# A change to a kernel

A Trainium2 kernel in Tile. Each change is traced through the code before it is run; then its result is given, and at the end why.

## The inputs

From the reference program:

~~~python
D_MODEL = 1024
BATCH = 1
SEQ = 512
DEPTH = 1
D_MIX = D_MODEL
W_CONF = D_MIX // 4
W_POOL = D_MIX // 4
W_SCONV = D_MIX // 4
W_ATTN = D_MIX - W_CONF - W_POOL - W_SCONV
CONF_WIDTH = 31
POOL_WINDOWS = (2, 4, 8, 16)
POOL_GROUP = W_POOL // len(POOL_WINDOWS)
SCONV_WIDTH = 3
ATTN_HEAD_DIM = 64
ATTN_HEADS = W_ATTN // ATTN_HEAD_DIM
ATTN_BLOCK = 128
SPLIT_SIZES = (W_CONF, W_CONF, W_POOL, W_SCONV, W_SCONV, W_SCONV, W_ATTN, W_ATTN, W_ATTN)
D_IN = sum(SPLIT_SIZES)
PEER_HEADS = 8
PEER_NKEYS = 128
PEER_EXPERTS = PEER_NKEYS * PEER_NKEYS
PEER_DKEY = 256
PEER_TOPK = 16
PEER_CHUNK = 128
DEEPNORM_ALPHA = (2 * DEPTH) ** 0.25
DEEPNORM_BETA = (8 * DEPTH) ** -0.25
LN_EPS = 1e-5
kernel_name = "hybrid_headgroup_peer_deepnorm"
_first_inputs = setup_inputs
_narrow_inputs = setup_inputs
~~~

The reference program's inputs, by name, type and shape:

~~~text
x: float32 [1, 512, 1024]
w_in: float32 [1, 1024, 2304]
conv_a_w: float32 [1, 31, 256]
conv_a_b: float32 [1, 256]
norm_a_g: float32 [1, 256]
norm_a_b: float32 [1, 256]
pool_w: float32 [1, 4, 64, 64]
pool_scale: float32 [1, 256]
conv_c_w: float32 [1, 3, 256]
w_out: float32 [1, 1024, 1024]
ln1_g: float32 [1, 1024]
ln1_b: float32 [1, 1024]
peer_wq: float32 [1, 1024, 2048]
peer_keys: float32 [1, 8, 2, 128, 128]
peer_u: float32 [1, 16384, 1024]
peer_v: float32 [1, 16384, 1024]
ln2_g: float32 [1, 1024]
ln2_b: float32 [1, 1024]
~~~

## The kernel

This version passes the check below. Parts that the changes do not touch are left out, as marked.

~~~python
from collections import deque
from contextlib import ExitStack
import numpy as np
import concourse.bass as bass
import concourse.tile as tile
from concourse import mybir
from concourse._compat import with_exitstack
F32 = mybir.dt.float32
FR = mybir.dt.float32r
F16 = mybir.dt.float16
BF = mybir.dt.bfloat16
I32 = mybir.dt.int32
U32 = mybir.dt.uint32
AF = mybir.ActivationFunctionType
OP = mybir.AluOpType
AX = mybir.AxisListType
PSUM = bass.MemoryType.PSUM
ALPHA = 2.0 ** 0.25
EPS = 1e-5
NEG = -1e30
T = 512
D = 1024
NI = 128
NB = T // 128
NH = 8
TOPK = 16
WINDOWS = (2, 4, 8, 16)
ROWLEN = [TOPK // (a + 1) for a in range(TOPK)]
START = np.concatenate([[0], np.cumsum(ROWLEN)[:-1]]).astype(np.float32)
NCAND = int(sum(ROWLEN))
ROWGROUPS = []
for _a in range(TOPK):
    if ROWGROUPS and ROWGROUPS[-1][2] == ROWLEN[_a]:
# ... lines 34 to 57 stand in the diff
    ntri = -(p[:, None] >= p[None, :]).astype(np.float32)
    mneg = (p[:, None] >= p[None, :]).astype(np.float32) * np.float32(NEG)
    nones = -np.ones((128, 128), np.float32)
    mean = np.full((128, 128), 1.0 / 256, np.float32)
    icnt = np.zeros((128, 2, 16), np.float32)
    for c in range(2):
        for h in range(2):
# ... lines 65 to 71 left out
    parts = dict(ident=ident, ntri=ntri, mneg=mneg, nones=nones, mean=mean, icnt=icnt.reshape(128, 32),
                 dstart=dstart, start=start, rank=rank, iota=iota)
    where, o = {}, 0
    for k, a in parts.items():
        where[k] = (o, a.shape[1])
        o += a.shape[1]
    return np.ascontiguousarray(np.concatenate(list(parts.values()), axis=1)), where
CST, WHERE = constants()
# ... lines 80 to 88 stand in the diff
    wts = ctx.enter_context(tc.tile_pool(name="wts", bufs=1))
    xtp = ctx.enter_context(tc.tile_pool(name="xtp", bufs=1))
    psw = ctx.enter_context(tc.tile_pool(name="psw", bufs=2, space=PSUM))
    dram = ctx.enter_context(tc.tile_pool(name="dram", bufs=1, space=bass.MemoryType.DRAM))
    def copy_act(o, i, scale=1.0):
        return act.activation(o, i, AF.Copy, scale=scale)
    def sub(o, a, b, eng=dve):
        eng.tensor_tensor(out=o, in0=a, in1=b, op=OP.subtract)
    def split(raw, hi, lo, eng=dve):
        copy_act(hi, raw)
        sub(lo, raw, hi.bitcast(F32), eng)
    def load_raw(src):
        raw = wts.tile([128, 8, 128], F32, name="wraw", bufs=3)
        sp.dma_start(raw, src)
        return raw
    def split_w(raw, eng=dve, where=wts, bufs=2):
        hi = where.tile([128, 8, 128], FR, name="whi", bufs=bufs)
        lo = where.tile([128, 8, 128], FR, name="wlo", bufs=bufs)
        split(raw, hi, lo, eng)
        return hi, lo
    def three_pass(ps, lhs, rhs, start, stop):
        (lh, ll), (rh, rl) = lhs, rhs
        pe.matmul(ps, lh, rh, start=start, stop=False)
        pe.matmul(ps, lh, rl, start=False, stop=False)
        pe.matmul(ps, ll, rh, start=False, stop=stop)
    def mm8(ps, w, xs, cols, ks=range(8)):
        for k in ks:
            three_pass(ps, (w[0][:, k, :], w[1][:, k, :]), (xs[0][:, k, cols], xs[1][:, k, cols]), k == 0, k == 7)
    ident = const.tile([128, 128], F32, name="ident")
    iota = const.tile([128, 128, 4], F16, name="iota")
    eps = const.tile([128, 1], F32, name="eps")
    one = const.tile([128, 1], F32, name="one")
    startc = const.tile([128, TOPK, TOPK], F16, name="startc")
    rankc = const.tile([128, TOPK, TOPK], F16, name="rankc")
    dstart = const.tile([128, TOPK], F32, name="dstart")
    i1T = const.tile([128, ND], F16, name="i1T")
# ... lines 125 to 137 stand in the diff
        fps = mixps.enter_context(tc.tile_pool(name="mps", bufs=1, space=PSUM))
        xh = mx.tile([128, 8, T], FR, name="bigh")
        xl = mx.tile([128, 8, T], FR, name="bigl")
        order = [2, 0, 12, 14, 16, 17, 3, 1, 13, 15, 4, 5, 10, 6, 11, 7, 8, 9]
        raws, splits = {}, {}
        def fetch(i):
            if i < len(order):
                raws[i] = load_raw(w_in[order[i]])
        def ready(i, eng=pool):
            if i in raws:
                splits[i] = split_w(raws.pop(i), eng)
        def ready_halves(i, eng):
            raw = raws.pop(i)
            splits[i] = [wts.tile([128, 8, 128], FR, name=n, bufs=2) for n in ("whi", "wlo")]
            for k in (slice(0, 4), slice(4, 8)):
                split(raw[:, k], *(t[:, k] for t in splits[i]), eng)
        xr = mx.tile([128, 8, T], F32, name="wo")
        def load_x(k):
            sp.dma_start(xr[:, k, :], xT[:, k, :])
        def split_x(k):
            split(xr[:, k, :], xh[:, k, :], xl[:, k, :])
        zero = mx.tile([128, T], BF, name="sp", bufs=1)
        dve.memset(zero, 0.0)
        wps = psw.tile([128, T], F32, name="w")
# ... lines 162 to 175 left out
        sp.dma_start(cva, conv_a)
        va = mx.tile([128, 4, 2], F32, name="va")
        sp.dma_start(va, vec_a)
        cs = mx.tile([128, NCS], F32, name="cs")
        sp.dma_start(cs, cst[:, :NCS])
        cs2 = mx.tile([128, CST.shape[1] - NCS], F32, name="ab", bufs=1)
        sp.dma_start(cs2, cst[:, NCS:])
        cvc = mx.tile([128, 2, 3], F32, name="cvc")
        sp.dma_start(cvc, conv_c)
        pw = mx.tile([128, 2, 128], F32, name="pw")
        pool.memset(pw, 0.0)
        for g in range(4):
            h = 64 * (g % 2)
            sp.dma_start(pw[h:h + 64, g // 2, h:h + 64], pool_w[g])
# ... lines 190 to 194 left out
        dve.tensor_copy(ident, cut("ident"))
        identb = mx.tile([128, 128], BF, name="identb")
        dve.tensor_copy(identb, cut("ident"))
        mneg = mx.tile([128, 128], BF, name="mneg")
# ... lines 199 to 203 left out
        ntri, nones, meanm = cut("ntri"), cut("nones"), cut("mean")
        tri = [mx.tile([128, 128], FR, name=n) for n in ("trir", "onesr")]
# ... lines 206 to 208 left out
        fills = deque()
        def soon(n, h):
            fills.insert(n, lambda: attn_p(h))
        def fill(n):
            for _ in range(n):
                if fills:
                    fills.popleft()()
        step = [0]
        begun = {}
        def begin(i):
            last = i == len(order) - 1
            ps = psw.tile([128, T], F32, name="w") if last else fps.tile([128, T], F32, name="b", bufs=3)
            mm8(ps, splits.pop(i), (xh, xl), slice(0, T))
            begun[i] = ps
        def project(n, consume):
# ... lines 224 to 227 left out
            ps = begun.pop(i)
# ... lines 229 to 238 left out
        def put(n, dst, c, scale=1.0):
            project(n, lambda ps: copy_act(dst[:, c, :], ps, scale=scale))
        def put_v(n, c):
            vT = mx.tile([128, T], F32, name="sg", bufs=2)
            project(n, lambda ps: copy_act(vT, ps))
# ... lines 244 to 249 left out
        OFF = [0, 512, 1024, 896]
        NK = [512, 384, 256, 128]
# ... lines 252 to 267 left out
        def attn_p(h):
            z, ab = att[h]
            s = mx.tile([128, 1280], F32, name="sp", bufs=1)
            dve.scalar_tensor_tensor(s, z[:, :1280], 0.0, ab, op0=OP.max, op1=OP.add)
            hi = mx.tile([128, 1280 - 128], FR, name="sh", bufs=1)
            lo = mx.tile([128, 1280 - 128], FR, name="ab", bufs=1)
# ... lines 274 to 279 left out
        def attn_s(h):
            z, s, hi, lo = att[h]
            for b in range(NB):
                for j in range(b, NB):
                    zb, cc = z[:, OFF[b] + 128 * (j - b):OFF[b] + NK[b]], slice(OFF[j], OFF[j] + NK[j])
                    last = j == NB - 1
# ... lines 286 to 348 left out
        def pool_in(n, c):
# ... lines 350 to 362 left out
            every = slice(0, 128)
# ... lines 364 to 391 left out
        for hf in range(2):
# ... lines 393 to 418 left out
        pm = fps.tile([128, T], F32, name="b", bufs=3)
# ... lines 420 to 422 left out
        for c in range(2):
            sub(hA[:, c, :], hA[:, c, :], pm)
            act.activation(sq[c], hA[:, c, :], AF.Square)
        ysp, wsp = {}, {}
        def y_split(k, y, hi, lo, eng=dve):
            copy_act(hi, y)
            sub(lo, y, hi.bitcast(F32), eng)
            ysp[k] = (hi, lo)
        def wo_split(k, eng=dve):
            raw = wo[0][:, k:k + 2, :]
            tiles = [wts.tile([128, 8, 128], FR, name=n, bufs=2).rearrange("p a c -> p (a c)").rearrange(
                "p (k c) -> p k c", k=2) for n in ("whi", "wlo")]
            split(raw, *tiles, eng)
            for i in range(2):
                wsp[k + i] = [t[:, i, :] for t in tiles]
        short_out(0, 0)
        attn_o(3)
        ylo = mx.tile([128, 2, T], FR, name="sh", bufs=1)
        for c in range(2):
            y_split(6 + c, qT[:, c, :], mx.tile([128, T], FR, name="pp", bufs=2), ylo[:, c, :], pool)
# ... lines 443 to 445 left out
        pv = fps.tile([128, T], F32, name="b", bufs=3)
# ... lines 447 to 449 left out
        act.activation(rs, pv, AF.Sqrt, bias=eps)
        dve.reciprocal(rs, rs)
        short_out(0, 1)
        yh = mx.tile([128, 8, T], FR, name="bigh")
        ylo = mx.tile([128, 2, T], FR, name="ua")
# ... lines 455 to 457 left out
        for c in range(2):
            dve.tensor_tensor(out=hA[:, c, :], in0=hA[:, c, :], in1=rs, op=OP.mult)
            act.activation(hA[:, c, :], hA[:, c, :], AF.Silu, bias=va[:, 2, c:c + 1], scale=va[:, 1, c:c + 1])
        mixps.close()
        fps = qctx.enter_context(tc.tile_pool(name="fps", bufs=1, space=PSUM))
        xb = mx.tile([128, 4, D], F32, name="bigl")
        lnr = [mx.tile([128, D], F32, name=n, bufs=1) for n in ("ab", "sp")]
        for b in range(NB):
            sp.dma_start(xb[:, b, :], x[128 * b:128 * b + 128, :])
        for i in range(2):
            sp.dma_start(lnr[i], ln[i:i + 1, :].to_broadcast([128, D]))
        hps = [0, 1]
        hraw = {h: load_raw(wq[h]) for h in (0, 1, 2)}
        hw = {}
        korder = (6, 7, 2, 3, 4, 5, 0, 1)
        first = [fps.tile([128, 512], F32, name="b", bufs=6) for _ in range(NB)]
        def mix_first(k):
            for b in range(NB):
                s = slice(128 * b, 128 * b + 128)
                three_pass(first[b], [y[:, s] for y in ysp[k]], wsp[k], k == korder[0], k == korder[-1])
        st = [mx.tile([128, 2, 6], F32, name="st", bufs=4) for _ in range(NB)]
        def add_half(b, hf, ps):
            cc = slice(512 * hf, 512 * hf + 512)
            r = xb[:, b, cc]
            dve.scalar_tensor_tensor(r, r, ALPHA, ps, op0=OP.mult, op1=OP.add)
            dve.bn_stats(st[b][:, hf, :], r)
# ... lines 484 to 490 left out
        for c in range(2):
            y_split(c, hA[:, c, :], yh[:, 4 + c, :], mx.tile([128, T], FR, name="sg", bufs=2))
# ... lines 493 to 495 left out
        wh = mx.tile([128, 8, 512], FR, name="kvh")
        wl = mx.tile([128, 8, 512], FR, name="wo")
        for k in (6, 2, 4, 0):
            split(wo[1][:, k:k + 2, :], wh[:, k:k + 2, :], wl[:, k:k + 2, :], dve if k in (6, 2) else pool)
        for h in hps:
            hw[h] = split_w(hraw[h], pool)
# ... lines 502 to 504 left out
        def mix_second(b):
            s = slice(128 * b, 128 * b + 128)
            ps = fps.tile([128, 512], F32, name="b", bufs=6)
            for i, k in enumerate(korder):
                three_pass(ps, [y[:, s] for y in ysp[k]], (wh[:, k, :], wl[:, k, :]), i == 0, i == 7)
            add_half(b, 1, ps)
            mvs[b] = mx.tile([128, 2], F32, name="mv", bufs=2)
            dve.bn_aggr(mvs[b], st[b].rearrange("p a b -> p (a b)"))
        def mix_norm(b):
            r, mv = xb[:, b, :], mvs.pop(b)
            sd = mx.tile([128, 1], F32, name="sd", bufs=2)
# ... lines 516 to 522 stand in the diff
            x1 = x1t.pop(b)
            for q in range(2):
                ps = fps.tile([128, 4, 128], F32, name="b", bufs=6)
# ... lines 526 to 542 stand in the diff
            mix_second(b)
            turn_x(b - 1)
            mix_norm(b)
        for h in hps:
            q_half(h, 0)
# ... lines 548 to 553 stand in the diff
        while ucount[0] <= min(b, NI - 1):
            uraw[ucount[0]] = load_raw(uT[ucount[0]])
            ucount[0] += 1
    def u_split(b, eng=dve, *where):
        while ucount[1] <= min(b, NI - 1):
# ... lines 559 to 565 stand in the diff
                gl[b] = ring[:, SG + b, :]
            else:
                gl[b] = mp.tile([128, ND], F32, name="gl", bufs=2)
            act.activation(gl[b], ps, AF.Gelu_apprx_tanh)
    def h_psum():
# ... lines 571 to 581 stand in the diff
    def ramp_owed(n):
        while n and ramp[2]:
            ramp_split()
# ... lines 585 to 591 stand in the diff
            if k == 0:
                ramp[1] = h_psum()
            h_part(b, ramp[1], [k])
            ramp[0] += 1
            if k == 7 and b not in extra:
                ramp[2] += 1
                if not keep:
                    ramp_owed(9)
    with ExitStack() as rctx:
        rt = rctx.enter_context(tc.tile_pool(name="rt", bufs=1, side="right"))
        keys = {}
        def keys_load(hp):
            if hp < 16:
                keys[hp] = rt.tile([128, 128], F32, name="keys", bufs=3)
                sp.dma_start(keys[hp], keysT[:, hp, :])
        for hp in range(3):
            keys_load(hp)
        bsA = rt.tile([128, NB, NH, TOPK], F32, name="bsA")
        i1A = rt.tile([128, NB, NH, TOPK], F32, name="i1A")
        i2A = rt.tile([128, NB, NH, TOPK], F32, name="i2A")
        pkz = [rt.tile([128, NB, TOPK + 1], F32, name=f"pkz{i}") for i in range(2)]
        i2z = [rt.tile([128, NB, TOPK + 1], F32, name=f"i2z{i}") for i in range(2)]
        for t in pkz + i2z:
            pool.memset(t[:, :, 0:1], 0.0)
        tops = {}
        def scores(hp, q):
            ps = fps.tile([128, NB, 128], F32, name="b", bufs=6)
            for b in range(NB):
                pe.matmul(ps[:, b, :], q[:, 128 * b:128 * b + 128], keys[hp], start=True, stop=True)
# ... lines 621 to 628 stand in the diff
                s8 = slice(8 * r8, 8 * r8 + 8)
                for b in range(NB):
                    dve.max(val[:, b, s8], src[:, b, :])
                for b in range(NB):
                    dve.max_index(idx[:, b, s8], val[:, b, s8], src[:, b, :])
                if r8 == 0:
                    for b in range(NB):
                        dve.match_replace(src[:, b, :], val[:, b, s8], src[:, b, :], -3e38)
        def route_a(hp, sc):
            h, half = divmod(hp, 2)
            if half == 0:
                tops[h] = (rt.tile([128, 2, NB, TOPK], F32, name="s_top", bufs=2),
                           rt.tile([128, 2, NB, TOPK], U32, name="i_top", bufs=2))
            s_top, i_top = tops[h]
            top16(s_top[:, half], i_top[:, half], sc)
            if half == 0:
                pool.tensor_scalar(pkz[h % 2][:, :, 1:], i_top[:, 0], 64.0, None, op0=OP.mult)
            else:
                pool.tensor_copy(i2z[h % 2][:, :, 1:], i_top[:, 1])
        def route_b(h):
            s_top, i_top = tops.pop(h)
            dl = rt.tile([128, 2, NB, TOPK], F32, name="dl", bufs=2)
            cand = rt.tile([128, NB, NCAND], F32, name="cand", bufs=2)
            for a, n, m in ROWGROUPS:
                s0 = int(START[a])
                pool.tensor_tensor(
                    out=cand[:, :, s0:s0 + n * m].rearrange("p t (a b) -> p t a b", a=n),
                    in0=s_top[:, 0, :, a:a + n][:, :, :, None].to_broadcast([128, NB, n, m]),
                    in1=s_top[:, 1, :, None, :m].to_broadcast([128, NB, n, m]), op=OP.add)
            for i, z in enumerate((pkz[h % 2], i2z[h % 2])):
                pool.tensor_tensor(out=dl[:, i], in0=z[:, :, 1:], in1=z[:, :, :TOPK], op=OP.subtract)
            pool.tensor_tensor(out=dl[:, 0], in0=dl[:, 0], in1=dstart[:, None, :].to_broadcast([128, NB, TOPK]), op=OP.add)
            return dl, cand
        def lookup(val, table, delta, dt=F32):
            ge = rt.tile([128, NB, TOPK, TOPK], F16, name="ge", bufs=2)
            dve.tensor_tensor(out=ge, in0=val[:, :, None, :].to_broadcast([128, NB, TOPK, TOPK]),
                              in1=table[:, None].to_broadcast([128, NB, TOPK, TOPK]), op=OP.is_ge)
            pr = rt.tile([128, NB, TOPK, TOPK], dt, name="pr", bufs=2)
            pool.tensor_tensor(out=pr, in0=ge, in1=delta[:, :, :, None].to_broadcast([128, NB, TOPK, TOPK]), op=OP.mult)
            return pr
        def add_up(dst, pr):
            with nc.allow_low_precision(reason="whole numbers below 2**14"):
                dve.tensor_reduce(out=dst, in_=pr.rearrange("p t a s -> p t s a"), axis=AX.X, op=OP.add)
        def add_half(dst, pr):
            n = TOPK // 2
            while n:
                o = pr[:, :, :n] if n > 1 else dst[:, :, None]
                dve.tensor_tensor(out=o, in0=pr[:, :, :n], in1=pr[:, :, n:2 * n], op=OP.add)
                n //= 2
        def route_c(h, dl, cand):
            pos = rt.tile([128, NB, TOPK], U32, name="pos", bufs=2)
            top16(bsA[:, :, h, :], pos, cand)
            pf = rt.tile([128, NB, TOPK], F16, name="pf", bufs=2)
            dve.tensor_copy(pf, pos)
            return dl, pf, lookup(pf, startc, dl[:, 0])
        def route_d(h, dl, pf, pr):
            pki = rt.tile([128, NB, TOPK], I32, name="pki", bufs=2)
            add_up(pki, pr)
            sti = rt.tile([128, NB, TOPK], I32, name="sti", bufs=2)
            dve.tensor_scalar(sti, pki, 63, None, op0=OP.bitwise_and)
            i1i = rt.tile([128, NB, TOPK], I32, name="i1i", bufs=2)
            dve.tensor_scalar(i1i, pki, 6, None, op0=OP.logical_shift_right)
            bf = rt.tile([128, NB, TOPK], F16, name="bf", bufs=2)
            sub(bf, pf, sti)
# ... lines 693 to 695 left out
            add_half(i2A[:, :, h, :], pr)
        def wq_load(hp):
            if hp < 16:
                hraw[hp] = load_raw(wq[hp])
        def wq_split(hp):
            if hp < 16:
# ... lines 702 to 709 stand in the diff
            if hp >= 14:
                extra.add(ucount[1])
                ramp_split(rt, 3)
            if hp < 16:
                ramp_fill(RFILL)
# ... lines 715 to 721 stand in the diff
        wq_load(3)
        wq_load(4)
        for hp in hps:
            sc[hp] = scores(hp, qs.pop(hp))
        wq_split(3)
        ramp_split()
        route_a(0, sc.pop(0))
        for hp in range(2, 17):
# ... lines 730 to 737 left out
            route_a(hp - 1, sc.pop(hp - 1))
            if hp < 16:
                sc[hp] = scores(hp, q)
# ... lines 741 to 745 left out
            else:
                h = hp // 2
                if h > 1:
                    route_e(h - 2, state.pop(h - 2))
                state[h - 1] = route_c(h - 1, *state[h - 1])
        ramp_fill(TFILL[0], True)
        gm = rt.tile([128, NB, 128], F32, name="sc", bufs=3)
        gh = gm.rearrange("p t (h k) -> p (t h) k", h=NH)
        bsv = bsA.rearrange("p t h k -> p (t h) k")
        every = [128, NB * NH, TOPK]
        sm = rt.tile([128, NB * NH], F32, name="sm")
        i1v = i1A.rearrange("p t h k -> p t (h k)")
        i2v = i2A.rearrange("p t h k -> p t (h k)")
        def turn(src):
            ps = fps.tile([128, T], F32, name="b", bufs=6)
            for b in range(SPT // 128, NB):
                pe.transpose(ps[:, 128 * b:128 * b + 128], src[:, b, :], ident)
            return ps[:, SPT:]
# ... lines 764 to 766 left out
        route_e(6, state.pop(6))
        sub(gh, bsv, bsv[:, :, 0:1].to_broadcast(every))
# ... lines 769 to 772 left out
        dve.tensor_reduce(out=sm, in_=gh, axis=AX.X, op=OP.add)
        dve.reciprocal(sm, sm)
        dve.tensor_tensor(out=gh, in0=gh, in1=sm[:, :, None].to_broadcast(every), op=OP.mult)
        ramp_owed(1)
        copy_act(i1T, turn(i1v))
        route_e(7, state.pop(7))
        gps = turn(gm)
        gf = rt.tile([128, NB, 128], F32, name="sc", bufs=3).rearrange("p t n -> p (t n)")[:, :ND]
        copy_act(gf, gps, scale=GSCALE)
        copy_act(gTh, gf)
        sub(gTl, gf, gTh)
        ramp_fill(TFILL[3], True)
# ... lines 785 to 800 stand in the diff
            return t[:, s].rearrange("p (g f) -> p g f", f=4)[:, :, None, :]
        B = where.tile([128, n4, 128, 4], F16, name="ohB", bufs=bufs)
        A = where.tile([128, n4, SG, 4], F16, name="ohA", bufs=bufs)
        Ag = where.tile([128, n4, 2 * SG, 4], F16, name="ohAg", bufs=bufs)
        every = [128, n4, SG, 4]
# ... lines 806 to 818 stand in the diff
            slot = (SG * q + i) % RB
# ... lines 820 to 847 stand in the diff
            vraw[b] = load_raw(v[128 * b:128 * b + 128, :].rearrange("p (a c) -> p a c", a=8))
    def v_split(b, eng=dve):
        if b < NI:
            if b < NI - 1:
                vh, vl = [mp2.tile([128, D], FR, name=n, bufs=2) for n in ("vh", "vl")]
            else:
                vh, vl = [wts.tile([128, 8, 128], FR, name=n, bufs=2).rearrange("p a c -> p (a c)") for n in ("whi", "wlo")]
            split(vraw.pop(b).rearrange("p a c -> p (a c)"), vh, vl, eng)
            vsp[b] = (vh, vl)
    def a_mul(b):
        if b < NI:
            af[b] = mp2.tile([128, ND], F32, name="af", bufs=2)
            dve.scalar_tensor_tensor(af[b], gl.pop(b), 1.0 / GSCALE, ring[:, b % RB, :], op0=OP.mult, op1=OP.mult)
    def a_high(b):
        if b < NI:
            A2[b] = mp2.tile([128, 2 * ND], FR, name="A2", bufs=2)
            copy_act(A2[b][:, :ND], af[b])
# ... lines 865 to 883 stand in the diff
            if tg == NG - 3:
# ... lines 885 to 1088 stand in the diff
    finish_d(t1, (0,))
    finish_r(t2)
    finish_c(t2)
def layout(inp):
    g = {k: np.asarray(a) for k, a in inp.items()}
    x = g["x"][0]
    r = {}
# ... lines 1096 to 1104 left out
    r["ln"] = np.concatenate([g[n] for n in ("ln1_g", "ln1_b", "ln2_g", "ln2_b")])
    r["wq"] = g["peer_wq"][0].reshape(8, 128, 16, 128).transpose(2, 1, 0, 3)
    r["keysT"] = g["peer_keys"][0].reshape(16, 128, 128).transpose(2, 0, 1)
    r["uT"] = g["peer_u"][0].reshape(128, 128, 8, 128).transpose(0, 3, 2, 1)
# ... lines 1109 to 1111 left out
def kernel(**inputs):
# ... lines 1113 to 1116 left out
    args = [nc.dram_tensor(f"in_{n}", a.shape, mybir.dt.from_np(a.dtype), kind="ExternalInput").ap()
            for n, a in arrays.items()]
    args.append(nc.dram_tensor("out_0", (T, D), F32, kind="ExternalOutput").ap())
# ... lines 1120 to 1122 left out
    return r.results[0]["out_0"].reshape(1, T, D)
~~~

## The check

Each version is built for the chip and then run in the instruction-level simulator with its race detector on. The run must end, and the outputs must be finite and agree with the reference within bounds. A version can fail by a data race, a semaphore race, a deadlock, NaN or inf, wrong values, a read of memory that it has not written, or a refusal by the build. The simulator fills memory that was never written with NaN and refuses most reads of bytes that still belong to an earlier tile. Tile gives a tile its slot at its first write; tiles of one tag take their slots in the order in which the code first writes them, while other ready work may be reordered; a deadlock over slots is found when the kernel is built.

## Change 1, to the kernel above

~~~diff
--- before.py
+++ after.py
@@ -34,24 +34,25 @@
         ROWGROUPS[-1][1] += 1
     else:
         ROWGROUPS.append([_a, 1, ROWLEN[_a]])
-SPT = 128
+SPT = 256
+NU = SPT // 128
 ND = T - SPT
 GSCALE = 4096.0
 SG = 32
 TG = 512 // SG
 NG = ND // TG
 NQ = NI // SG
-RB = 48
-RAMP = RB - SG
+RB = 64
+RAMP = 16
 RFILL = 3
 TFILL = (20, 12, 4, 2, 4)
-WG = (2, 1)
-WH = (2, 1)
-WV = 1
 NWARM = 11
-GC = (1, 2, 0)
-LEAD = 2 * SG - RB
 GA = 3
+NGAT = 8
+EH = 16
+SPW = (5, 3, 5)
+SPB = (14, 30, 32)
+GWIN = ((15, 31), (32, 62), (64, 94))
 def constants():
     p = np.arange(128)
     ident = np.eye(128, dtype=np.float32)
@@ -80,9 +81,8 @@
 NCS = WHERE["start"][0]
 @with_exitstack
 def hybrid_kernel(ctx, tc, cst, xT, x, w_in, conv_a, vec_a, pool_w, conv_c, w_out, ln,
-                  wq, keysT, uT, u, v, out, dbg=None):
+                  wq, keysT, uT, u, v, out):
     nc = tc.nc
-    dbg = dbg or {}
     act, dve, pe, pool, sp = nc.scalar, nc.vector, nc.tensor, nc.gpsimd, nc.sync
     ctx.enter_context(tc.manual_schedule())
     const = ctx.enter_context(tc.tile_pool(name="const", bufs=1))
@@ -125,13 +125,13 @@
     i2T = const.tile([128, ND], F16, name="i2T")
     gTh = const.tile([128, ND], F16, name="gTh")
     gTl = const.tile([128, ND], F16, name="gTl")
-    idx0 = const.tile([128, 128], I32, name="idx0")
-    gs0 = const.tile([128, 128], F32, name="gs0")
-    x1T = (xtp.tile([128, 8, T], FR, name="x1Th"), xtp.tile([128, 8, T], FR, name="x1Tl"))
-    x1s = xtp.tile([128, D], F32, name="x1s")
+    x1Td = tuple(xtp.tile([128, 8, ND], FR, name=n) for n in ("x1Tdh", "x1Tdl"))
+    x1s = [xtp.tile([128, D], F32, name=f"x1s{i}") for i in range(NU)]
     x1d = dram.tile([128, NB, D], F32, name="x1d")
     qctx = ctx.enter_context(ExitStack())
     qsp = qctx.enter_context(tc.tile_pool(name="qsp", bufs=2, side="right"))
+    x1Ts = tuple(qsp.tile([128, 8, SPT], FR, name=n, bufs=1) for n in ("x1Tsh", "x1Tsl"))
+    x1T = (x1Ts, x1Td)
     with ExitStack() as fctx:
         mx = fctx.enter_context(tc.tile_pool(name="mx", bufs=1))
         mixps = fctx.enter_context(ExitStack())
@@ -516,7 +516,7 @@
             act.activation(sd, mv[:, 1:2], AF.Sqrt, bias=eps)
             dve.scalar_tensor_tensor(r, r, mv[:, 0:1], lnr[0], op0=OP.subtract, op1=OP.mult)
             dve.reciprocal(sd, sd)
-            x1 = x1s if b == 0 else r
+            x1 = x1s[b] if b < NU else r
             dve.scalar_tensor_tensor(x1, r, sd, lnr[1], op0=OP.mult, op1=OP.add)
             x1t[b] = x1
         def turn_x(b):
@@ -526,17 +526,18 @@
                 for i in range(4):
                     k = 4 * q + i
                     pe.transpose(ps[:, i, :], x1[:, 128 * k:128 * k + 128], ident)
-                hi = x1T[0][:, 4 * q:4 * q + 4, 128 * b:128 * b + 128]
+                c = 128 * b % SPT
+                hi, lo = [t[:, 4 * q:4 * q + 4, c:c + 128] for t in x1T[b // NU]]
                 copy_act(hi, ps)
-                sub(x1T[1][:, 4 * q:4 * q + 4, 128 * b:128 * b + 128], ps, hi.bitcast(F32))
-            if b > 0:
+                sub(lo, ps, hi.bitcast(F32))
+            if b >= NU:
                 act.dma_start(x1d[:, b, :], x1)
         hq = {}
         def q_half(h, hf):
             if hf == 0:
                 hq[h] = fps.tile([128, T], F32, name="b", bufs=6)
             cc = slice(256 * hf, 256 * hf + 256)
-            mm8(hq[h][:, cc], hw[h], x1T, cc)
+            mm8(hq[h][:, cc], hw[h], x1T[hf], slice(0, 256))
         mix_second(0)
         mix_norm(0)
         for b in range(1, NB):
@@ -548,6 +549,9 @@
         turn_x(NB - 1)
     mp = ctx.enter_context(tc.tile_pool(name="mp", bufs=1))
     ring = mp.tile([128, RB, ND], F32, name="ring")
+    idxs = [mp.tile([128, 128], I32, name=f"idx{i}") for i in range(NU)]
+    gss = [mp.tile([128, 128], F32, name=f"gs{i}") for i in range(NU)]
+    idxT = mp.tile([128, SPT], I32, name="idxT")
     usplit, uraw, gl = {}, {}, {}
     ucount = [0, 0]
     def u_load(b):
@@ -559,7 +563,7 @@
             usplit[ucount[1]] = split_w(uraw.pop(ucount[1]), eng, *where)
             ucount[1] += 1
     def h_part(b, ps, ks):
-        mm8(ps, usplit[b], x1T, slice(SPT, T), ks)
+        mm8(ps, usplit[b], x1Td, slice(0, ND), ks)
         if ks[-1] == 7:
             usplit.pop(b)
             if b < RAMP:
@@ -571,11 +575,10 @@
         return psw.tile([128, 512], F32, name="w")[:, :ND]
     def h_block(b):
         h_part(b, h_psum(), range(8))
-    dense = "noexp" not in dbg
     ramp = [0, None, 0]
     extra = set()
     def ramp_split(*where):
-        if dense and ucount[1] < RAMP:
+        if ucount[1] < RAMP:
             u_load(ucount[1])
             u_split(ucount[1], pool, *where)
             u_load(ucount[1])
@@ -585,7 +588,7 @@
             ramp[2] -= 1
             n -= 1
     def ramp_fill(n, keep=False):
-        for _ in range(n if dense else 0):
+        for _ in range(n):
             b, k = divmod(ramp[0], 8)
             if b == ucount[1]:
                 return
@@ -621,8 +624,6 @@
             keys_load(hp + 3)
             sc = rt.tile([128, NB, 128], F32, name="sc", bufs=3)
             copy_act(sc, ps)
-            if "sc" in dbg:
-                sp.dma_start(dbg["sc"][:, hp], sc)
             return sc
         def top16(val, idx, src):
             for r8 in range(2):
@@ -702,8 +703,10 @@
                 hw[hp] = split_w(hraw.pop(hp), pool, rt, 3)
         def q_proj(hp):
             ps = fps.tile([128, T], F32, name="b", bufs=6)
-            mm8(ps, hw.pop(hp), x1T, slice(0, T))
-            q = qsp.tile([128, T], F32, name="qs", bufs=2)
+            w = hw.pop(hp)
+            for hf in range(2):
+                mm8(ps[:, 256 * hf:256 * hf + 256], w, x1T[hf], slice(0, 256))
+            q = rt.tile([128, T], F32, name="qs", bufs=2)
             copy_act(q, ps)
             return q
         def ramp_more(hp):
@@ -715,7 +718,7 @@
         sc, state, qs = {}, {}, {}
         for h in hps:
             q_half(h, 1)
-            qs[h] = qsp.tile([128, T], F32, name="qs", bufs=2)
+            qs[h] = rt.tile([128, T], F32, name="qs", bufs=2)
             copy_act(qs[h], hq[h])
             if h == 0:
                 wq_split(2)
@@ -785,16 +788,16 @@
         copy_act(i2T, turn(i2v))
         ramp_owed(9)
         ramp_fill(TFILL[4])
-        if "g" in dbg:
-            sp.dma_start(dbg["g"], gm)
-            sp.dma_start(dbg["i1"], i1v)
-            sp.dma_start(dbg["i2"], i2v)
-        dve.scalar_tensor_tensor(idx0, i1v[:, 0, :], 128.0, i2v[:, 0, :], op0=OP.mult, op1=OP.add)
-        dve.tensor_copy(gs0, gm[:, 0, :])
+        ef = rt.tile([128, NU, 128], F32, name="ef")
+        dve.scalar_tensor_tensor(ef, i1v[:, :NU, :], 128.0, i2v[:, :NU, :], op0=OP.mult, op1=OP.add)
+        eps_ = fps.tile([128, T], F32, name="b", bufs=6)
+        for i in range(NU):
+            dve.tensor_copy(idxs[i], ef[:, i, :])
+            pe.transpose(eps_[:, 128 * i:128 * i + 128], ef[:, i, :], ident)
+            dve.tensor_copy(gss[i], gm[:, i, :])
+        dve.tensor_copy(idxT, eps_[:, :SPT])
     qctx.close()
-    if "noexp" in dbg:
-        return
-    def g_hot(q, tg, where, bufs, eng=dve):
+    def g_hot(q, tg, where, bufs):
         s = slice(tg * TG, tg * TG + TG)
         n4 = TG // 4
         def four(t):
@@ -806,13 +809,14 @@
         def hot_a():
             dve.tensor_tensor(out=A, in0=four(i1T).to_broadcast(every),
                               in1=iota[:, None, SG * q:SG * q + SG, :].to_broadcast(every), op=OP.is_equal)
-            eng.tensor_tensor(out=Ag[:, :, SG:, :], in0=A, in1=four(gTl).to_broadcast(every), op=OP.mult)
         def hot_h():
             dve.tensor_tensor(out=Ag[:, :, :SG, :], in0=A, in1=four(gTh).to_broadcast(every), op=OP.mult)
+        def hot_l():
+            dve.tensor_tensor(out=Ag[:, :, SG:, :], in0=A, in1=four(gTl).to_broadcast(every), op=OP.mult)
         def hot_b():
             dve.tensor_tensor(out=B, in0=four(i2T).to_broadcast([128, n4, 128, 4]),
                               in1=iota[:, None].to_broadcast([128, n4, 128, 4]), op=OP.is_equal)
-        return (hot_a, hot_b, hot_h), (q, tg, B, Ag)
+        return (hot_b, hot_a, hot_h, hot_l), (q, tg, B, Ag)
     def ring_parts(q):
         i = 0
         while i < SG:
@@ -820,28 +824,13 @@
             n = min(SG - i, RB - slot)
             yield i, slot, n
             i += n
-    def g_sum(q, tg, B, Ag, ps):
-        for t in range(TG):
-            g, f = divmod(t, 4)
-            pe.matmul(ps[:, t, :], B[:, g, :, f], Ag[:, g, :SG, f], start=True, stop=False)
-            pe.matmul(ps[:, t, :], B[:, g, :, f], Ag[:, g, SG:, f], start=False, stop=True)
+    def g_token(q, tg, B, Ag, ps, t):
+        g, f = divmod(t, 4)
+        pe.matmul(ps[:, t, :], B[:, g, :, f], Ag[:, g, :SG, f], start=True, stop=False)
+        pe.matmul(ps[:, t, :], B[:, g, :, f], Ag[:, g, SG:, f], start=False, stop=True)
+    def g_out(q, tg, ps):
         for i, slot, n in ring_parts(q):
             copy_act(ring[:, slot:slot + n, tg * TG:tg * TG + TG].rearrange("p s t -> p t s"), ps[:, :, i:i + n])
-    def g_half(q, tg, B, Ag, half):
-        ps = psw.tile([128, TG // 2, 2, SG], F32, name="w")
-        t0 = half * TG // 2
-        for t in range(TG // 2):
-            g, f = divmod(t0 + t, 4)
-            pe.matmul(ps[:, t].rearrange("p a b -> p (a b)"), B[:, g, :, f], Ag[:, g, :, f], start=True, stop=True)
-        adds = []
-        for i, slot, n in ring_parts(q):
-            dst = ring[:, slot:slot + n, tg * TG + t0:tg * TG + t0 + TG // 2].rearrange("p s t -> p t s")
-            copy_act(dst, ps[:, :, 0, i:i + n])
-            adds.append((dst, ps[:, :, 1, i:i + n]))
-        def add():
-            for dst, low in adds:
-                dve.tensor_tensor(out=dst, in0=low, in1=dst, op=OP.add)
-        return add
     vraw, vsp, A2, af = {}, {}, {}, {}
     def v_load(b):
         if b < NI:
@@ -865,19 +854,12 @@
     def a_low(b):
         if b < NI:
             sub(A2[b][:, ND:], af.pop(b), A2[b][:, :ND].bitcast(F32))
-    def v_tile(b, i):
-        (vh, vl), a = vsp[b], A2[b]
-        t0, acc = tiles[i]
-        c = t0 - SPT
-        for hf in range(2):
-            cc = slice(512 * hf, 512 * hf + 512)
-            three_pass(acc[hf], (a[:, c:c + 128], a[:, ND + c:ND + c + 128]), (vh[:, cc], vl[:, cc]), b == 0, b == NI - 1)
     with tc.tile_pool(name="gps", bufs=4, space=PSUM) as gps, tc.tile_pool(name="gsb", bufs=1) as gsb:
         ahead = deque()
         NGH = 8 * RAMP - ramp[0] - 6
         for tg in range(NG + GA):
             if tg < NG:
-                make, mm = g_hot(0, tg, gsb, GA + 1, dve if tg < 2 else pool)
+                make, mm = g_hot(0, tg, gsb, GA + 1)
                 for f in make:
                     f()
                 ahead.append(mm)
@@ -885,204 +867,251 @@
                 v_load(0)
                 v_load(1)
             if tg >= GA:
-                g_sum(*ahead.popleft(), gps.tile([128, TG, SG], F32, name="g"))
+                mm = ahead.popleft()
+                ps = gps.tile([128, TG, SG], F32, name="g")
+                for t in range(TG):
+                    g_token(*mm, ps, t)
+                g_out(*mm[:2], ps)
                 ramp_fill((tg - GA + 1) * NGH // NG - (tg - GA) * NGH // NG)
     mp2 = ctx.enter_context(tc.tile_pool(name="mp2", bufs=1))
     dots = mp2.tile([128, 128], F32, name="dots")
     coef = mp2.tile([128, 128], F32, name="coef")
-    def gather(table, idx, j):
-        t = mp2.tile([128, D], F32, name="gat", bufs=4)
-        pool.indirect_dma_start(out=t, out_offset=None, in_=table,
-                                in_offset=bass.IndirectOffsetOnAxis(ap=idx[:, j:j + 1], axis=0))
-        return t
-    gats = {}
-    def sparse_u(i, idx, xs, j):
-        junk = mp2.tile([128, D], BF, name="junk", bufs=1)
-        dve.scalar_tensor_tensor(junk, gats.pop(("u", i, j)), 1.0, xs, op0=OP.mult, op1=OP.mult, accum_out=dots[:, j:j + 1])
-    def sparse_act(gs, j0, n):
-        s = slice(j0, j0 + n)
-        act.activation(coef[:, s], dots[:, s], AF.Gelu_apprx_tanh)
-        pool.tensor_tensor(out=coef[:, s], in0=coef[:, s], in1=gs[:, s], op=OP.mult)
-    def sparse_v(i, idx, f, j):
-        t = gats.pop(("v", i, j))
-        if j == 0:
-            dve.tensor_scalar(f, t, coef[:, 0:1], None, op0=OP.mult)
-        else:
-            dve.scalar_tensor_tensor(f, t, coef[:, j:j + 1], f, op0=OP.mult, op1=OP.add)
-    lnp = []
-    def load_ln2():
-        for i in range(2):
-            t = wts.tile([128, 8, 128], F32, name="wraw", bufs=3).rearrange("p a c -> p (a c)")
-            sp.dma_start(t, ln[2 + i:3 + i, :].to_broadcast([128, D]))
-            lnp.append(t)
+    coefT = mp2.tile([128, 4, 32], F32, name="coefT")
+    expand = mp2.tile([128, 4, EH, 32], F32, name="expand")
+    pacc = ctx.enter_context(tc.tile_pool(name="pacc", bufs=1, space=PSUM))
+    tiles = [(t0, [pacc.tile([128, 512], F32, name=f"acc{t0}_{hf}") for hf in range(2)]) for t0 in range(SPT, T, 128)]
+    facc = [pacc.tile([128, 512], F32, name=f"facc{hf}") for hf in range(2)]
+    hbank, gbank = [psw.tile([128, 512], F32, name="w") for _ in range(2)]
+    gats, gq, sparse = {}, deque(), deque()
+    held = [0]
+    def pull():
+        while gq and held[0] < NGAT:
+            kind, i, j = gq.popleft()
+            t = mp2.tile([128, D], F32, name="gat", bufs=NGAT)
+            table, idx = (u, idxs[i][:, j:j + 1]) if kind == "u" else (v, idxT[:, 128 * i + j:128 * i + j + 1])
+            pool.indirect_dma_start(out=t, out_offset=None, in_=table,
+                                    in_offset=bass.IndirectOffsetOnAxis(ap=idx, axis=0))
+            gats[kind, i, j] = t
+            held[0] += 1
+    def sparse_u(i, j):
+        t = gats.pop(("u", i, j))
+        dve.scalar_tensor_tensor(t, t, 1.0, x1s[i], op0=OP.mult, op1=OP.mult, accum_out=dots[:, j:j + 1])
+        held[0] -= 1
+    def sparse_act(i):
+        act.activation(coef, dots, AF.Gelu_apprx_tanh)
+        dve.tensor_tensor(out=coef, in0=coef, in1=gss[i], op=OP.mult)
+    def sparse_turn():
+        ps = hbank[:, 256:384]
+        pe.transpose(ps, coef, ident)
+        copy_act(coefT.rearrange("p a b -> p (a b)"), ps)
+    def sparse_expand(k):
+        pool.memset(expand, 0.0)
+        flat = expand.rearrange("p a b c -> p a (b c)")
+        copy_act(flat[:, :, EH * k:EH * k + 33 * (EH - 1) + 1:33], coefT[:, :, EH * k:EH * k + EH])
+    def sparse_v(i, r):
+        ts = [gats.pop(("v", i, 32 * j + r)) for j in range(4)]
+        for hf in range(2):
+            for j in range(4):
+                pe.matmul(facc[hf][32 * j:32 * j + 32, :], expand[:, j, r % EH, :], ts[j][:, 512 * hf:512 * hf + 512],
+                          start=r == 0, stop=r == 31)
+        held[0] -= 4
     fin = {}
     def finish_a(key, f, x1):
-        r = mp2.tile([128, D], F32, name="gat", bufs=4)
         fs = mp2.tile([128, 4], F32, name="fs", bufs=4)
         sums, mean, sd = fs[:, 0:2], fs[:, 2:3], fs[:, 3:4]
         for hf in range(2):
             cc = slice(512 * hf, 512 * hf + 512)
-            dve.scalar_tensor_tensor(r[:, cc], x1[:, cc], ALPHA, f[hf], op0=OP.mult, op1=OP.add,
+            dve.scalar_tensor_tensor(x1[:, cc], x1[:, cc], ALPHA, f[hf], op0=OP.mult, op1=OP.add,
                                      accum_out=sums[:, hf:hf + 1])
         dve.tensor_scalar(mean, sums[:, 0:1], sums[:, 1:2], -1.0 / D, op0=OP.add, op1=OP.mult)
         junk = mp2.tile([128, D], BF, name="junk", bufs=1)
-        act.activation(junk, r, AF.Square, bias=mean, accum_out=sd)
-        fin[key] = (r, x1, mean, sd)
+        act.activation(junk, x1, AF.Square, bias=mean, accum_out=sd)
+        fin[key] = (x1, mean, sd)
     def finish_s(key):
         sd = fin[key][-1]
         act.activation(sd, sd, AF.Sqrt, scale=1.0 / D, bias=eps)
     def finish_b(key):
-        r, y, mean, sd = fin[key]
-        dve.scalar_tensor_tensor(y, r, mean, lnp[0], op0=OP.add, op1=OP.mult)
-        fin[key] = (y, sd)
+        r, mean, sd = fin[key]
+        dve.scalar_tensor_tensor(r, r, mean, lnp[0], op0=OP.add, op1=OP.mult)
     def finish_r(key):
-        r, sd = fin[key]
+        r, mean, sd = fin[key]
         dve.reciprocal(sd, sd)
     def finish_c(key, halves=(0, 1)):
-        r, sd = fin[key]
+        r, mean, sd = fin[key]
         for hf in halves:
             cc = slice(512 * hf, 512 * hf + 512)
             dve.scalar_tensor_tensor(r[:, cc], r[:, cc], sd, lnp[1][:, cc], op0=OP.mult, op1=OP.add)
             sp.dma_start(out[key:key + 128, cc], r[:, cc])
     def finish_d(key, halves=(0, 1)):
-        r, sd = fin[key]
+        r, mean, sd = fin[key]
         cc = slice(512 * halves[0], 512 * halves[-1] + 512)
         copy_act(r[:, cc], r[:, cc], scale=sd)
         for hf in halves:
             cc = slice(512 * hf, 512 * hf + 512)
             pool.tensor_tensor(out=r[:, cc], in0=r[:, cc], in1=lnp[1][:, cc], op=OP.add)
             sp.dma_start(out[key:key + 128, cc], r[:, cc])
-    facc = mp2.tile([128, D], F32, name="facc")
-    sparse, gq = deque(), deque()
-    units = [(0, idx0, gs0, x1s, 128)]
-    W = 32
-    for i, idx, gs, xs, n in units:
-        for g in range(n // W + 1):
-            for j in range(W):
-                if g * W < n:
-                    gq.append(("u", i, idx, W * g + j))
-                    sparse.append((1, lambda i=i, idx=idx, xs=xs, j=W * g + j: sparse_u(i, idx, xs, j)))
-                if g > 0:
-                    gq.append(("v", i, idx, W * (g - 1) + j))
-                    sparse.append((1, lambda i=i, idx=idx, j=W * (g - 1) + j: sparse_v(i, idx, facc, j)))
-            if g * W < n:
-                sparse.append((0, lambda gs=gs, g=g: sparse_act(gs, W * g, W)))
-        nsp = len(sparse)
-    def pull():
-        if gq:
-            kind, i, idx, j = gq.popleft()
-            gats[(kind, i, j)] = gather(u if kind == "u" else v, idx, j)
+    def add_u(i, j):
+        gq.append(("u", i, j))
+        sparse.append((1, lambda: sparse_u(i, j)))
+    def add_v(i, r):
+        for j in range(4):
+            gq.append(("v", i, 32 * j + r))
+        sparse.append((4, lambda: sparse_v(i, r)))
+        if r == EH - 1:
+            sparse.append((0, lambda: sparse_expand(1)))
+    def add_act(i):
+        sparse.append((0, lambda: sparse_act(i)))
+    def add_turn():
+        sparse.append((0, sparse_turn))
+        sparse.append((0, lambda: sparse_expand(0)))
+    for j in range(128):
+        add_u(0, j)
+    add_act(0)
+    for k in range(32):
+        for j in range(4):
+            add_u(1, 4 * k + j)
+        if k == 0:
+            add_turn()
+        add_v(0, k)
+    add_act(1)
+    sparse.append((0, lambda: finish_a(0, facc, x1s[0])))
+    for k in range(32):
+        if k == 0:
+            add_turn()
+        add_v(1, k)
+    sparse.append((0, lambda: finish_a(128, facc, x1s[1])))
+    debt = [0]
     def work(n):
-        for _ in range(n):
-            if sparse:
-                used, f = sparse.popleft()
-                f()
-                if used:
-                    pull()
-    pacc = ctx.enter_context(tc.tile_pool(name="pacc", bufs=1, space=PSUM))
-    tiles = [(t0, [pacc.tile([128, 512], F32, name=f"acc{t0}_{hf}") for hf in range(2)]) for t0 in range(SPT, T, 128)]
+        debt[0] += n
+        while sparse and debt[0] > 0:
+            used, f = sparse.popleft()
+            f()
+            debt[0] -= used
+            pull()
+    quota = [SPW[0]] * SPB[0] + [SPW[1]] * (SPB[1] - SPB[0]) + [SPW[2]] * (SPB[2] - SPB[1])
+    done, last = sum(quota), NI - 6 - len(quota)
+    for i in range(last):
+        quota.append((512 - done) * (i + 1) // last - (512 - done) * i // last)
+    pull()
     v_split(0)
     a_mul(0)
     a_high(0)
     a_low(0)
     ramp_fill(100)
-    for _ in range(3):
-        pull()
     groups = deque((q, tg) for q in range(1, NQ) for tg in range(NG))
-    hot = deque()
-    small, large = deque(), deque()
-    halves = [0]
+    hot, ready_g, cur = deque(), deque(), [None, None, 0]
     def hot_next():
         if groups:
-            (hot_a, hot_b, hot_h), mm = g_hot(*groups.popleft(), mp2, 2, pool)
-            small.extend(((mm[:2], hot_a), (mm[:2], hot_h)))
-            large.append((mm[:2], hot_b))
-            hot.append(mm)
-    def piece(queue):
-        if queue:
-            queue.popleft()[1]()
-    def next_half():
-        mm, half = hot[0], halves[0] % 2
-        for queue in (small, large):
-            while queue and queue[0][0] == mm[:2]:
-                piece(queue)
-        add = g_half(*mm, half)
-        if half:
-            hot.popleft()
+            make, mm = g_hot(*groups.popleft(), mp2, 2)
+            hot.extend((mm[:2], f) for f in make)
+            ready_g.append(mm)
+    def hot_work(n):
+        for _ in range(n):
+            if hot:
+                hot.popleft()[1]()
+    owed = [0]
+    def g_step():
+        if owed[0] <= 0:
+            return
+        owed[0] -= 1
+        if cur[0] is None:
+            cur[0], cur[1], cur[2] = ready_g.popleft(), gbank.rearrange("p (t s) -> p t s", s=SG), 0
+            while hot and hot[0][0] == cur[0][:2]:
+                hot_work(1)
+        g_token(*cur[0], cur[1], cur[2])
+        cur[2] += 1
+        if cur[2] == TG:
+            g_out(*cur[0][:2], cur[1])
+            cur[0] = None
             hot_next()
-        halves[0] += 1
-        return add
+    window = {}
+    for q, (lo, hi) in enumerate(GWIN, 1):
+        for i in range(lo, hi):
+            window[i] = ND * (i - lo + 1) // (hi - lo) - ND * (i - lo) // (hi - lo)
+    def v_tile(b, i, slots):
+        (vh, vl), a = vsp[b], A2[b]
+        t0, acc = tiles[i]
+        c = t0 - SPT
+        lhs = (a[:, c:c + 128], a[:, ND + c:ND + c + 128])
+        for hf in range(2):
+            cc = slice(512 * hf, 512 * hf + 512)
+            rhs = (vh[:, cc], vl[:, cc])
+            for p, (x, y) in enumerate(((0, 0), (0, 1), (1, 0))):
+                pe.matmul(acc[hf], lhs[x], rhs[y], start=b == 0 and p == 0, stop=b == NI - 1 and p == 2)
+                slots()
+    def h_run(b, slots):
+        ps = hbank[:, :ND]
+        (wh, wl) = usplit.pop(b)
+        for k in range(8):
+            for p, (w, x) in enumerate(((wh, 0), (wh, 1), (wl, 0))):
+                pe.matmul(ps, w[:, k, :], x1Td[x][:, k, :], start=k == 0 and p == 0, stop=k == 7 and p == 2)
+                slots()
+        gl[b] = mp2.tile([128, ND], F32, name="gl", bufs=2)
+        act.activation(gl[b], ps, AF.Gelu_apprx_tanh)
+    hot_next()
+    hot_next()
     for b in range(NI - 2):
         run_h = RAMP <= b + 1 < NI - 1
-        fill_g = LEAD - 1 <= b % SG < SG - 1 and b < NI - SG
-        if b == 0:
-            hot_next()
-            hot_next()
+        n = window.get(b, 0)
+        total = 36 if run_h else 12
+        seen = [0, 0]
+        def slots():
+            seen[0] += 1
+            k = n * seen[0] // total
+            while seen[1] < k:
+                seen[1] += 1
+                owed[0] += 1
+                g_step()
         if b + 2 >= RAMP:
-            u_split(b + 2, pool if fill_g else dve)
+            u_split(b + 2)
             u_load(b + 4)
         if not run_h:
             a_mul(b + 1)
-        if fill_g:
-            piece(large)
-        v_split(b + 1, pool if fill_g else dve)
+        v_split(b + 1)
         v_load(b + 2)
-        work(WG[b % len(WG)] if fill_g else WH[0] if run_h else WV)
+        if n:
+            hot_work(2)
+        if b < len(quota):
+            work(quota[b])
         if run_h:
-            h_block(b + 1)
+            h_run(b + 1, slots)
             a_mul(b + 1)
         a_high(b + 1)
         if b == NI - 3:
-            h_block(NI - 1)
+            h_run(NI - 1, lambda: None)
         for i in range(len(tiles)):
-            v_tile(b, i)
-            adds = [next_half() for _ in range(GC[i] if fill_g else 0)]
+            v_tile(b, i, slots)
             if i == 0:
-                if fill_g:
-                    piece(small)
                 a_low(b + 1)
-            if i == 0 and run_h and not fill_g:
-                work(WH[1])
-            if fill_g:
-                for add in adds:
-                    add()
-                if i == 0:
-                    piece(large)
-                if i == 1:
-                    piece(small)
-                    piece(small)
-            elif b % SG == LEAD - 2 and i < 2:
-                piece(small)
-                piece(large)
-                piece(small)
+                if n:
+                    hot_work(2)
         if b == NI - 6:
             work(1000)
-        if b == NI - 4:
-            finish_a(0, [facc[:, :512], facc[:, 512:]], x1s)
-    def load_x1(i, t):
+    lnp = []
+    for i in range(2):
+        t = wts.tile([128, 8, 128], F32, name="wraw", bufs=3).rearrange("p a c -> p (a c)")
+        sp.dma_start(t, ln[2 + i:3 + i, :].to_broadcast([128, D]))
+        lnp.append(t)
+    xres = []
+    for i in range(len(tiles)):
+        t = mp2.tile([128, D], F32, name="gat", bufs=NGAT)
         sp.dma_start(t, x1d[:, tiles[i][0] // 128, :])
-        return t
-    load_ln2()
-    xres = [load_x1(0, mp2.tile([128, D], F32, name="gat", bufs=4))]
-    finish_b(0)
+        xres.append(t)
     a_mul(NI - 1)
     v_split(NI - 1)
     a_high(NI - 1)
     a_low(NI - 1)
-    finish_s(0)
-    finish_r(0)
-    for i, n in ((1, "whi"), (2, "wlo")):
-        xres.append(load_x1(i, wts.tile([128, 8, 128], F32, name=n, bufs=2).rearrange("p a c -> p (a c)")))
-    finish_d(0)
-    t0, t1, t2 = [t for t, acc in tiles]
-    for i in range(3):
+    for key in (0, 128):
+        finish_s(key)
+        finish_b(key)
+        finish_r(key)
+        finish_d(key)
+    t1, t2 = [t for t, acc in tiles]
+    for i in range(2):
         for b in (NI - 2, NI - 1):
-            v_tile(b, i)
+            v_tile(b, i, lambda: None)
         finish_a(tiles[i][0], tiles[i][1], xres[i])
         finish_s(tiles[i][0])
-        if i == 1:
-            finish_r(t0)
-            finish_d(t0)
         finish_b(tiles[i][0])
     finish_r(t1)
     finish_c(t1, (1,))
~~~

### Trace

1. Hunks in order.
 - Constants: `SPT=256`, so `ND=256`, `NG=16`; `RB=64`, `RAMP=16`; windows and quotas are new.
 - `idx0`/`gs0` leave `const`. `x1T` becomes `x1Ts` (pool `qsp`) plus `x1Td` (`xtp`), and there are two `x1s` tiles.
 - `mix_norm`, `turn_x`, `q_half`: new column indexing.
 - `mp` gains `idxs`, `gss`, `idxT`.
 - `h_part`, `q_proj`, `qs` tag moved to `rt`; `dbg` and `dense` removed.
 - `ef` is transposed into an `fps` bank.
 - `g_hot` has four pieces; `g_token`/`g_out` replace `g_sum`/`g_half`.
 - `mp2`: `coefT`, `expand`, eight `gat` slots. PSUM: four `acc`, two `facc`, `hbank`, `gbank`.
 - Sparse queue, main loop and tail are rewritten.

2. `x1T` halves. `c = 128*b % SPT` gives 0,128,0,128 and `x1T[b // NU]` gives s,s,d,d. `q_half(h,0)` runs after the loop has turned b=0..2, so `x1Ts` is complete. `q_half(h,1)` follows `turn_x(3)`. The two halves share a bank, but the first group has ended when the second starts; the Trainium skill's PSUM page says a start clears bits, not data. `x1d` is written for b=2,3 and read at `tiles[i][0] // 128` = 2,3. Closed.

3. `qsp` closes at `qctx.close()`. Does anything read `x1Ts` afterwards? `h_part` and `h_run` read `x1Td` only, and `q_proj` lies inside `rctx`. Closed.

4. Space, final phase, in bytes.
 - const: 512+1024+32+32+512+512+64+4·512 = 4736.
 - wts: 3·4096+2·8192 = 28672 (`wraw`, `whi`, `wlo` two each).
 - xtp: 16384+8192 = 24576.
 - mp: 65536+4·512+1024 = 68608.
 - mp2: dots/coef 1024, coefT 512, expand 8192, gat 32768, fs 128, junk 2048, vh/vl 16384, gl 2048, af 2048, A2 4096, oh tiles 2·(4096+1024+2048)=14336; sum 83584.
 - Total 210176, against about 208 KiB. It fits by about 2,600. The same sum for the old version gives 212736, so the method agrees with a version that builds.

 Route phase, change only: const −2048, xtp −12288, qsp +12288, mp −8192, rt +4096 (`qs`) +1024 (`ef`) = −5120. Mix phase: −2048. Closed.

5. PSUM banks. During `gps`: 2 `psw` + 4. Afterwards 2 + 4 `acc` + 2 `facc` = 8. `hbank` and `gbank` take both `w` slots, while `ramp_fill(100)` later in the code still writes a `w` tile. Could it deadlock? A slot is taken at first write. `gbank` and `hbank` are first written at b=15. The dense loop leaves about 6 ramp steps and `ramp_fill(100)` finishes them before b=0, so their tiles are free by then. Closed.

6. Ramp counts. `8*RAMP` = 128 steps, as with the old 48−32. `h_run` begins at block 16 (b=15); `u_split(16)` comes at b=14. Two `whi`/`wlo` slots hold b+1 and b+2. Block 127 is split at b=125 and used by `h_run(NI-1)` there. Closed.

7. Ring. Ramp results use slots 32..47. q=1 writes slots 32..63 from b=15; the last ramp reader, `a_mul(15)`, is emitted at b=14. q=1 has 16 tokens per trip over b=15..30, done before `a_mul(32)` at b=31. q=2 writes slots 0..31 at b=32..61: `a_mul(31)` was at b=30, and the first reader `a_mul(64)` is at b=63. q=3 writes 32..63 at b=64..93: `a_mul(63)` was at b=62, and `a_mul(96)` is at b=95. `ring_parts` yields one full part each time. Closed.

8. Slot arithmetic. `h_run` makes 24 calls and `v_tile` 2·2·3=12, matching `total` = 36; every window trip has b≥15, thus `run_h`. At the last call k=n. 768 tokens = 48 groups of 16, exactly the `groups` deque, so `ready_g.popleft()` never meets an empty deque. Before a group's first token its pieces are drained. A third group's pieces join `hot` only after the first group's `g_out`, so two `oh` slots suffice.

9. Could `g_token` inside an open `h_run` group or `acc` group clear its bits? `gbank` is its own bank, with each token pair closed before the next. `sparse_turn` writes `hbank[:, 256:384]`, the bank of `h_run`; but `work` runs before `h_run`, never inside it, and the gelu read of the other columns is ordered by the same-tile tracking. Closed.

10. Index tile. `ef` is at most 16383, exact in fp32. `eps_` columns 0..255 are written by two transposes and read as `[:, :SPT]`. `idxT[:, 128*i+tok]` holds the 128 experts of one token down the partitions. `idxs[i]` is the untransposed form for u. `gss` copies `gm` while it is live. Closed.

11. `expand`. The flat step is 33 from 16k: element m falls at 32m+(m+16k), row m, column 16k+m. For k=1 the stop is 16+495+1=512, in bounds, with 16 elements against `coefT[:, :, 16:32]`. `sparse_v` with r uses row `r % 16`, column r, so output row 32j+r gets token 32j+r, and `ts[j]` was gathered with column `32*j + r`. `sparse_expand(1)` is queued after r=15. Memset covers all other entries. Correct.

12. Legality of `facc[hf][32*j:32*j+32, :]`. Output starts at 0/32/64/96 are column tiles, width 32, K=128, both operands F32, N=512 in one bank. Does start for j=1 clear j=0? The skill's PSUM page limits the zero region to the quadrants written; each j has its own quadrant. Different column tiles may share a bank. The second unit's start at r=0 follows `finish_a(0, facc, ...)` in code, a tracked overwrite after read. Closed.

13. Gather queue. Order of `gq` equals consumption order. The initial `pull` fills 8; each u frees one, each v four. At a v step all 8 held entries are the front of the order, so its four are present. A gather on the Pool queue waits only for work emitted earlier. The memset of `expand` waits for earlier matmuls. No cycle.

14. Buffers of unit order. `sparse_act(0)` reads `dots` before u(1,·) rewrites it. `coef` is transposed before `sparse_act(1)`. `x1s[0]` is overwritten in place by `finish_a` after its last dot, and `x1s[1]` likewise. Each DVE instruction has at most one PSUM input.

15. Quota: 70+48+10=128 over 32 trips, then 384 over 90, total 512 = the used sum. `work(1000)` at b=122 runs what remains, including `finish_a(128)`.

16. Tail. `wraw`: v 127 plus two ln rows = 3 slots. `gat`: two of eight. `fs`: four keys in four slots. `lnp` is bound before `finish_b`. The first `finish_b` comes after both ln loads. `t1, t2` match two tiles; `finish_c(t1,(1,))` and `finish_d(t1,(0,))` cover the halves. Closed.

17. Weighing. No fault was found. The riskiest new access is the column-tiled accumulation into `facc`, closed by its quadrant-aligned slice and `start=r == 0`; next is the final space total, about 2,600 bytes under the limit. Unseen lines (parts of the route loop) leave a remainder of doubt. The forecast is a pass.

Verdict before the run: it passes the check (chance of passing: 86 in 100).

### Result

The version passed the check. It also gave the right result on a Trainium2 chip.

## Why change 1 passed

A near version deadlocked:

~~~text
DeadlockException: Deadlock detected!
Tile wraw_7829 (needed by I-7830, InstDMACopy from kernel.py::102) is waiting for a slot of tag 'wraw' (without tag= or offset=, a tile's tag is its name) of pool 'wts' (bufs=3); all of that tag's slots are held by wraw_7631, wraw_7745, wraw_7751.
Tile ohB_7805 (needed by I-7813, InstTensorTensor from kernel.py::817) is waiting for a slot of tag 'ohB' (without tag= or offset=, a tile's tag is its name) of pool 'mp2' (bufs=2); all of that tag's slots are held by ohB_7419, ohB_7616.
[cut]
~~~

From that version to this one:

~~~diff
--- before.py
+++ after.py
@@ -1019,5 +1019,4 @@
             while hot and hot[0][0] == cur[0][:2]:
                 hot_work(1)
-            hot_next()
         g_token(*cur[0], cur[1], cur[2])
         cur[2] += 1
@@ -1025,4 +1024,5 @@
             g_out(*cur[0][:2], cur[1])
             cur[0] = None
+            hot_next()
     window = {}
     for q, (lo, hi) in enumerate(GWIN, 1):
~~~

Only two `ohB`/`ohA`/`ohAg` slots exist in `mp2` (`g_hot(*groups.popleft(), mp2, 2)`). They hold the group whose tokens run and the next one. `g_step` calls `hot_next()` only after `g_out`, so a third group's pieces enter `hot` when the first group's last `g_token` already stands earlier in the code.

The near version called `hot_next()` before the group's first token. In the q=1 window (16 tokens a trip) a group begins and ends in one trip, which hides it. In the next window a trip brings 8 or 9 tokens, yet `hot_work(2)` twice emits four pieces, a whole group. `hot_b` of the third group is then reached with some of the first group's tokens unissued. That trip is a hand count, not run.

The message fits: `ohB_7805` waits, its slots held by `ohB_7419` and `ohB_7616`. DVE stands at that `is_equal`, so likely the later splits behind it never run, the three `wraw` tiles stay held and `wraw_7829` waits. By inference, the cycle closes where PE, before it reaches the remaining tokens, needs DVE work behind that `is_equal`: a split, the `A2` work, or a `sparse_u` whose freed `gat` slot a later gather needs. The cut message does not show which, and an early request whose remaining tokens need none of these would resolve.

The rule, from the code and message: a slot may not be asked for, in an in-order stream, ahead of work that the reads which free it still need; asking only after those reads is always safe from this. The build found the cycle, so nothing reached a chip.

The trace in hindsight. The forecast was right, and step 8 decided it: "A third group's pieces join `hot` only after the first group's `g_out`" is exactly the line pair that separates the near version. Recounted: 210176 bytes and about 2,600 spare, 212736 for the old version, 36 slots a trip, 48 groups, 512 sparse units. Step 8 did not follow the queue cycle that an earlier call would make, though its conclusion needs none. Steps 9 and 12 lean on tile tracking for order; the run and the chip result settle those, as well as the column-tiled `facc`. Step 17 fairly names the left-out route lines as doubt.

To carry over. When a change moves the call that queues the next group's writes into a tag with few slots, count the groups live at that tag's next first write, including windows where consumption slows, and check that the oldest group's last reader is already issued.
